# A change to a kernel

A Trainium2 kernel in Tile. Each change is traced through the code before it is run; then its result is given, and at the end why.

## The inputs

From the reference program:

~~~python
D_MODEL = 1024
BATCH = 1
SEQ = 512
DEPTH = 2
N_A = DEPTH // 2
N_B = DEPTH - N_A
N_VRES = max(N_A - 1, 0)
HEAD_DIM = 64
N_HEADS = D_MODEL // HEAD_DIM
D_FF = 4 * D_MODEL
DECAY_LORA = 64
AAA_LORA = 64
MV_LORA = 32
GATE_LORA = 160
Q_BLOCK = 128
N_MOD = 6
NORM_EPS = 1e-6
GN_EPS = 64e-5
L2_EPS = 1e-12
DEPTH_2 = 1
DN_HEADS = 8
DN_HEAD_DIM = 128
DN_WIDTH = DN_HEADS * DN_HEAD_DIM
CONV_K = 5
CHUNK = 64
MLA_HEADS = 8
Q_LORA = 512
KV_LORA = 256
NOPE_DIM = 128
ROPE_DIM = 64
V_DIM = 128
QK_DIM = NOPE_DIM + ROPE_DIM
MLA_WIDTH = MLA_HEADS * V_DIM
ROPE_THETA = 10000.0
N_EXPERTS = 16
CAPACITY_FACTOR = 2
D_EXPERT = 1024
N_BRANCHES = 2
EPS = 1e-6
IN_SPLITS = (3 * DN_WIDTH,
             DN_WIDTH,
             2 * DN_HEADS,
             2 * DN_HEADS,
             Q_LORA,
             KV_LORA,
             ROPE_DIM,
             N_BRANCHES * D_MODEL)
N_IN = sum(IN_SPLITS)
_drawn_inputs = setup_inputs
def setup_inputs(seed=0):
    out = dict(first_inputs(seed))
    for name, value in second_inputs(seed + 1).items():
        if name != "x":
            out[name + "_2"] = value
    return out
def setup_inputs(seed=0):
    import zlib
    import numpy as np
    out = dict(_drawn_inputs(seed))
    spreads = {}
    factors = {'rw_w1': 8.0,
     'rw_w2': 8.0,
     'rw_kk': 5.01,
     'rw_ka': 4.448,
     'rw_lnw': 4.926,
     'rw_lnb': 8.0,
     'kv_norm_g': 8.0,
     'kv_mod_b': 8.0,
     'kv_kg': 8.0,
     'fx_qg': 8.0,
     'final_g': 2.766,
     'b_mod_2': 3.941,
     'g_mix_2': 5.59,
     'a_log_2': 2.767,
     'dn_o_gain_2': 7.481,
     'q_gain_2': 8.0,
     'w_uq_2': 4.487,
     'kv_gain_2': 8.0,
     'g_ffn_2': 4.936}
    for name, (base, spread) in spreads.items():
        noise = np.random.default_rng([zlib.crc32(name.encode()), seed]).standard_normal(out[name].shape)
        drawn = base * np.exp(spread * noise) if base else spread * noise
        out[name] = __import__('jax').numpy.asarray(drawn.astype(out[name].dtype))
    for name, factor in factors.items():
        out[name] = (out[name] * factor).astype(out[name].dtype)
    return out
~~~

## The kernel

This version passes the check below. Parts that the changes do not touch are left out, as marked.

~~~python
import contextlib
import itertools
import numpy as _np
import concourse.bass as bass
import concourse.bacc as _bacc
import concourse.tile as _tile
from concourse import mybir
from concourse.bass_utils import run_bass_kernel_spmd as _run
F32 = mybir.dt.float32
F32R = mybir.dt.float32r
I32 = mybir.dt.int32
AF = mybir.ActivationFunctionType
OP = mybir.AluOpType
# ... lines 14 to 17 left out
T = 512
# ... lines 19 to 31 left out
PR = 1
PRG = 0
NPRE = 2
PPL = 2
PCTX = lambda self: contextlib.nullcontext()
# ... lines 37 to 44 stand in the diff
FG = ()
G4 = 3
GA_ = (0, 0, 0, 0, 2, 2, 1, 0)
GB_ = (0, 0, 0, 0, 2, 2, 2, 2)
SK = (0, 0)
# ... lines 50 to 70 left out
def _consts():
# ... lines 72 to 76 left out
    c["gmask"] = _np.concatenate([s < t, s <= t], 1)
    s1 = _np.tile((_np.arange(512) % 64 != 0)[None], (128, 1))
    for nh in (1, 2):
        hs, sl = _np.zeros((128, 2, 32)), _np.zeros((128, 8, nh))
        for hd in range(nh):
            for a in range(2):
                for b in (0, 16):
                    hs[hd * 64:hd * 64 + 128 // nh, a, nh * a + hd + b] = 1
                    for j in range(4):
                        sl[32 * j + nh * a + hd + b, 4 * a + j, hd] = 1
        c[f"hsum{nh}"], c[f"hsel{nh}"] = hs.reshape(128, 64), sl.reshape(128, 8 * nh)
    c["part"] = _np.stack([i % 32 >= 16, _np.where(i % 32 < 16, 1, -1)], 1)
    s2 = _np.concatenate([_np.zeros((128, 384)), _np.where(i[None, :] <= i[:, None], 0.0, -1e30)], 1)
    c["bo2"] = i[:, None] // 64 == _np.arange(2)[None]
    c["modsel"] = (i[:, None] % 32 == i[None, :] % 32) * 1.0
# ... lines 92 to 95 left out
    c["qscale"] = _np.where(i[:, None] % 16 == 0, 128.0 ** -0.5, 1.0)
    c["invf"] = (10000.0 ** (-(i % 32) / 32.0))[:, None]
    rot = _np.zeros((128, 128))
    for m in range(128):
        rot[m + 32 if m % 64 < 32 else m - 32, m] = -1.0 if m % 64 < 32 else 1.0
    c["rot"] = rot
    c["iota64"] = _np.tile(_np.arange(1, 65)[None], (128, 1))
# ... lines 103 to 115 stand in the diff
    ("rw_lnw", 8), ("rw_lnb", 8),
    ("kv_norm_g", 8), ("kv_mod_b", 16), ("final_g", 8), ("b_mod_2", 48), ("g_mix_2", 8),
    ("g_ffn_2", 8), ("conv_w_2", 120), ("g_final_2", 8), ("q_gain_2", 4), ("kv_gain_2", 2),
    ("dn_o_gain_2", 1),
]
_HEADS = [("kv_kg", 64, 2), ("fx_qg", 64, 2), ("kv_fb", 16, 1)]
def _pcols(inp):
    out, off, o = [], {}, 0
    for n, k in _COLS:
        out.append(_np.asarray(inp[n]).reshape(k, 128).T)
        off[n] = o
        o += k
    for n, k, r in _HEADS:
        v = _np.concatenate([_np.asarray(inp[n]).reshape(k)] * r)
        v = _np.concatenate([v, _np.zeros(128 - v.size, v.dtype)])
# ... lines 131 to 133 left out
    return _np.ascontiguousarray(_np.concatenate(out, 1)), off
class K:
    def __init__(self, tc, nc, A, coff, poff):
        self.tc, self.nc, self.A = tc, nc, A
        self.coff, self.poff = coff, poff
# ... lines 139 to 144 stand in the diff
        return f"{s}{self.n}"
    def s(self, dt=F32, shape=None):
        if self.fs:
            return self.fp.tile([128, 512], dt, name=self.nm("f"), tag="f")
        return self.sp.tile([128, 512] if shape is None else shape, dt, name=self.nm("s"), tag="s")
    def psr(self):
        return self.bank("b")
    def ps(self):
# ... lines 153 to 159 stand in the diff
        return t
    def col(self, name, i=0, n=1):
        o = self.poff[name] + i
        return self.P[:, o:o + n]
    def open_weights(self, wel=2048):
        self.wel = wel
        self.wcm = self.tc.tile_pool(name=self.nm("wp"), bufs=2, side="right", reuse_waits="tile")
        self.wp = self.wcm.__enter__()
    def close_weights(self):
        self.wcm.__exit__(None, None, None)
    def wsplit(self, src, shape, lo_eng=None):
        nc = self.nc
        raw = self.wp.tile(shape, F32, name=self.nm("wr"), tag="wr")
# ... lines 173 to 179 stand in the diff
        (lo_eng or nc.vector).tensor_tensor(lo, raw, hi.bitcast(F32), op=OP.subtract)
        return hi, lo
    def wsplit_slots(self, W):
        nc = self.nc
        out = []
# ... lines 185 to 189 left out
    def split(self, src, hi=None, lo=None, lo_eng=None):
        nc = self.nc
        hi = hi or self.s(F32R)
        lo = lo or self.s(F32R)
        nc.scalar.activation(hi, src, AF.Copy)
        (lo_eng or nc.vector).tensor_tensor(lo, src, hi.bitcast(F32), op=OP.subtract)
        return hi, lo
    def dense_fm(self, W, h, n0, n1, use, kt0=0):
        self.dense_cols(W, h, [[(c, min(128, n1 - c))] for c in range(n0, n1, 128)], use, kt0)
    def dense_cols(self, W, h, tiles, use, kt0=0, pre=(), first=0):
# ... lines 200 to 203 left out
        for n, (m0, m1) in enumerate(zip(m0s, m0s[1:])):
# ... lines 205 to 215 left out
            with self.tc.issue_after(self.hold.ins) if late else contextlib.nullcontext():
                if n < len(pre):
                    hi, lo = pre[n]
                    if not isinstance(hi, list):
                        hi, lo = ([t[:, k] for k in range(nk)] for t in (hi, lo))
                else:
                    hi, lo = self.wsplit([(slice(a, a + w), W[kt0 * 128:(kt0 + nk) * 128, c:c + w].rearrange("(k p) n -> p k n", p=128))
                                          for a, c, w in runs], [128, nk, o])
                    hi, lo = ([t[:, k] for k in range(nk)] for t in (hi, lo))
# ... lines 225 to 236 left out
        self.dense_tmc(W, h, [[(c, 512)] for c in range(n0, n1, 512)], use)
    def dense_tmc(self, W, h, blocks, use):
# ... lines 239 to 241 left out
        for cb, runs in enumerate(blocks):
            pts = [self.ps() for _ in range(4)]
            ks = self.wel // 512
            for k0 in range(0, nk, ks):
                src, o = [], 0
# ... lines 247 to 250 left out
                hi, lo = self.wsplit(src, [128, kn, w])
# ... lines 252 to 260 left out
    def headsum(self, pss, sqs, a, nh):
        for j, sq in enumerate(sqs):
            self.nc.tensor.matmul(pss[32 * j:32 * j + 32], self.cst(f"hsum{nh}")[:, a * 32:a * 32 + 32], sq,
                                  start=(a == 0), stop=(a == 1), skip_group_check=True)
    def spread(self, r, nh):
# ... lines 266 to 271 left out
        sel = []
        for g in range(2):
            t = self.s(F32R)
            nc.vector.tensor_copy(t.rearrange("p (h m) -> p h m", m=m),
                                  self.cst(f"hsel{nh}")[:, g * n:g * n + n].unsqueeze(2).to_broadcast([128, n, m]))
            sel.append(t)
        def get(i):
            o = (i % 4) * 128
            pt = self.ps()
            nc.tensor.matmul(pt, sel[i // 4][:, o:o + 128], rr, start=True, stop=True)
            return pt
        return get
    def mod_setup(self):
# ... lines 285 to 293 stand in the diff
        nc = self.nc
        steps = [(job, hb, kh, j) for job in jobs for hb in range(2) for kh in range(2) for j in (0, 2)]
        def load(i):
            (_, W, v, _, _), hb, kh, j = steps[i]
            raw = self.mq.tile([128, 2, 512], F32, name=self.nm("mr"), tag="mr", bufs=4)
            r0, c0 = kh * 512 + j * 128, v * 1024 + hb * 512
            nc.sync.dma_start(raw, W[r0:r0 + 256, c0:c0 + 512].rearrange("(k p) n -> p k n", p=128))
            return raw
        held = [load(i) for i in range(3)]
        for i, ((cn, W, v, bias, out), hb, kh, j) in enumerate(steps):
            if i + 3 < len(steps):
                held.append(load(i + 3))
            raw = held.pop(0)
# ... lines 307 to 310 left out
            for d in range(2):
                q = slice(32 * (j + d), 32 * (j + d) + 32)
                nc.tensor.matmul(pt[q], self.crep[cn][:, kh * 4 + j + d, :], raw[:, d],
                                 start=(kh == 0), stop=(kh == 1), skip_group_check=True)
            if kh and j:
                nc.vector.transpose(tp[:, hb * 16:hb * 16 + 16, :].rearrange("p a b -> p (a b)"), pt)
                if hb:
                    po = self.bank("m")
                    nc.tensor.matmul(po[:, :32], self.cst("modsel"), tp[:, :, 0], start=True, stop=True)
# ... lines 320 to 323 left out
    def mod_vgen(self, jobs):
        nc = self.nc
        steps = [(job, hb, k) for job in jobs for hb in range(2) for k in range(0, 8, 2)]
        def load(i):
            (_, W, v, _, _), hb, k = steps[i]
            raw = self.mq.tile([128, 2, 512], F32, name=self.nm("mr"), tag="mr", bufs=4)
# ... lines 330 to 332 left out
        held = [load(i) for i in range(3)]
        for i, ((cn, W, v, bias, out), hb, k) in enumerate(steps):
            if i + 3 < len(steps):
                held.append(load(i + 3))
            raw = held.pop(0)
# ... lines 338 to 345 left out
            if hb and k == 6:
                pt = self.bank("m")
                a3 = acc.rearrange("p h (m i) -> p (h m) i", i=128)
                for j in range(4):
                    q = slice(32 * j, 32 * j + 32)
                    nc.tensor.matmul(pt[q, 0:256], self.cst("ones")[:, 0:32], a3[:, :, q], start=True, stop=True,
                                     skip_group_check=True)
# ... lines 353 to 363 left out
    def sumsq(self, xT, w=None):
# ... lines 365 to 378 left out
        pt = self.ps()
        for k, t in enumerate(terms):
            nc.tensor.matmul(pt, self.cst("ones"), t, start=(k == 0), stop=(k == len(terms) - 1))
# ... lines 382 to 384 left out
    def rstd_of(self, pt):
        nc = self.nc
        ln = self.s()
        nc.scalar.activation(ln, pt, AF.Ln, scale=1.0 / D, bias=self.cst("eps")[:, 0:1])
        r = self.s()
        nc.scalar.activation(r, ln, AF.Exp, scale=-0.5)
        return r
# ... lines 392 to 399 left out
        nc.scalar.activation(l2, p2, AF.Ln, scale=1.0 / D, bias=e[:, 3:4])
# ... lines 401 to 407 left out
    def norm_mod(self, xT, rstd, G, sh, new=None):
        nc = self.nc
        out, ts, hs = [], [], []
        for k in range(len(xT) + 2):
# ... lines 412 to 415 left out
            if 0 < k <= len(xT):
                j = k - 1
                hi, lo = (new(), new()) if new else (self.s(F32R), self.s(F32R))
# ... lines 419 to 427 left out
            if k > 1:
                j = k - 2
                hi, lo = out[j]
# ... lines 431 to 435 left out
    def mod_pgen(self, job):
        nc = self.nc
        cn, W, v, bias, out = job
        held = []
        for i in range(8):
            r0, c0 = i % 4 * 256, v * 1024 + i // 4 * 512
            raw = self.s(), self.s()
# ... lines 443 to 447 left out
        for i in range(8):
            raw, pt = held.pop(0), pts[i // 4]
# ... lines 450 to 455 left out
        for i, pt in enumerate(pts):
            tp = self.s()
            nc.vector.transpose(tp, pt)
            nc.tensor.matmul(po[:, i * 16:i * 16 + 16], self.cst("modsel"), tp[:, 0:512:32], start=(i == 0), stop=(i == 1),
                             skip_group_check=True)
# ... lines 461 to 464 left out
    def rwkv(self, x_dram, G, sh, gt, xT):
        nc, tc, A = self.nc, self.tc, self.A
        C0 = float(_np.exp(-0.5))
        self.open_weights(1024)
        rstd = self.rstd_fm(xT)
# ... lines 470 to 520 left out
        def decay(p):
            fs = slice(p * 128, p * 128 + 128)
# ... lines 523 to 573 left out
        held = []
# ... lines 575 to 578 left out
        def make_r(p, pt):
# ... lines 580 to 584 left out
            W = self.wp.tile([128, 8, 65], F32, name=self.nm("W"), tag="w65")
# ... lines 586 to 602 left out
            for tt in range(4):
                nc.tensor.matmul(pbon[:, tt * 16 + 2 * p:tt * 16 + 2 * p + 2], prod[:, tt * 128:tt * 128 + 128],
                                 self.cst("bo2"), start=(p == 0 and tt == 0), stop=(p == 7 and tt == 3),
                                 skip_group_check=True)
            self.spare(SR[p % 2])
            v3 = lambda x, hf: x[:, hf * 256:hf * 256 + 256].rearrange("p (c t) -> p c t", t=64)
            for hf in range(2):
# ... lines 610 to 612 left out
                cs = slice(hf * 4, hf * 4 + 4)
# ... lines 614 to 622 left out
        idn = self.cst("ident")
        Y = [[None, None] for tt in range(4)]
        with tc.tile_pool(name="rwb", bufs=2, side="right", reuse_waits="tile") as bp:
# ... lines 626 to 633 left out
            def prepare(hf):
# ... lines 635 to 638 left out
                for p in range(8):
# ... lines 640 to 643 left out
                    for hd in range(2):
                        q = slice(hd * 64, hd * 64 + 64)
                        for ci in range(4):
                            cs = slice(ci * 128, ci * 128 + 128)
# ... lines 648 to 685 left out
                P = bp.tile([128, 32, 32], F32, name=self.nm("P"), tag="p4", bufs=P4)
# ... lines 687 to 730 left out
                st = self.mp.tile([128, 2, 8], F32, name=self.nm("st"), tag="st8", bufs=4)
# ... lines 732 to 743 left out
            GH = []
# ... lines 745 to 866 left out
        for tt in range(2):
# ... lines 868 to 870 left out
        for p in range(8):
# ... lines 872 to 875 left out
            G, H = GH[p]
# ... lines 877 to 891 left out
    def mlp(self, xT, G, sh, gt, up, down, sp, fill, pre=(), prime=None):
        nc = self.nc
        rstd = self.rstd_fm(xT)
# ... lines 895 to 917 left out
        nc.scalar.activation(r, pss, AF.Ln, scale=1.0 / n, bias=self.cst("eps")[:, 0:1])
        nc.scalar.activation(r, r, AF.Exp, scale=-0.5)
        return self.spread(r, 2)
    def attend(self, units, score, finish, ahead=2):
        held = [score(u) for u in units[:ahead]]
# ... lines 923 to 927 left out
    def fox(self, xT, Gkv, shkv, G, sh, gt):
        nc, tc, A = self.nc, self.tc, self.A
# ... lines 930 to 933 left out
        vpm = tc.tile_pool(name="vp", bufs=1, side="right", reuse_waits="tile")
        vp = vpm.__enter__()
        self.open_weights(1024)
        rstd = self.rstd_fm(xT)
# ... lines 938 to 978 left out
        on = self.s()
# ... lines 980 to 1009 left out
        idn = self.cst("ident")
# ... lines 1011 to 1059 left out
            st = self.mp.tile([128, 4], F32, name=self.nm("st"), tag="st", bufs=8)
# ... lines 1061 to 1093 left out
        xT = self.load_x(xd)
# ... lines 1095 to 1121 left out
    def behind(self, by=1000000, slots=True):
        tc = self.tc
        p, fs, fb = tc.cur_priority, self.fs, self.fb
        tc.cur_priority = p + by
        self.fs, self.fb = slots, True
        yield
        self.fs, self.fb = fs, fb
        tc.cur_priority = p
    def run(self, gen):
        for _ in gen:
# ... lines 1132 to 1147 left out
        for i, (W, kt0, nk, tiles, h, use, tm) in enumerate(chunks):
# ... lines 1149 to 1171 left out
    def fm_chunks(self, W, cols, h, use, nk=8, kt0=0, per=1):
# ... lines 1173 to 1176 left out
    def dn_gates(self, pt):
        nc, A = self.nc, self.A
# ... lines 1179 to 1181 left out
        T = lambda n: self.mp.tile([128, 4, 16], F32, name=n, bufs=1)
        B, Gm, w, e, l, sm = (T(n) for n in ("gB", "gG", "gw", "ge", "gl", "gs"))
# ... lines 1184 to 1186 left out
        pt = self.ps()
        for tt in range(4):
            nc.tensor.transpose(pt[:, tt * 32:tt * 32 + 32], t[0:32, tt * 128:tt * 128 + 128], self.cst("ident")[0:32, 0:32])
# ... lines 1190 to 1192 left out
        nc.vector.tensor_scalar(B, B, 0.5, 0.5, op0=OP.mult, op1=OP.add)
        nc.vector.scalar_tensor_tensor(e, Gm, -1.0, Gm, op0=OP.mult, op1=OP.max)
        nc.scalar.activation(e, e, AF.Exp, scale=-1.0)
# ... lines 1196 to 1219 left out
        nc.vector.tensor_tensor(BL, B, EL, op=OP.mult)
        return dict(B=B, G=Gm, EG=EG, ET=ET, nEG=nEG, nB=nB, BL=BL)
    def tri_inverse2(self, bp, UB):
        nc = self.nc
        P = bp.tile([128, 32, 32], F32, name=self.nm("P"), tag="p4", bufs=P4)
# ... lines 1225 to 1269 left out
        H = [slice(0, 64), slice(64, 128)]
        T2 = bp.tile([128, 16, 64], F32, name=self.nm("T2"), tag="p4", bufs=P4)
        W2 = bp.tile([128, 16, 64], F32, name=self.nm("W2"), tag="p4", bufs=P4)
        idn = self.cst("ident")
# ... lines 1274 to 1302 left out
        nc.scalar.activation(y, pt, AF.Identity, scale=cw(2))
# ... lines 1304 to 1307 left out
        nc.scalar.activation(th, y, AF.Tanh, scale=0.5)
        nc.vector.scalar_tensor_tensor(y, th, 1.0, y, op0=OP.add, op1=OP.mult)
        return y
    def dn_group(self, bp, tiles, gi, gs, Zs, out):
        nc = self.nc
        idn = self.cst("ident")
# ... lines 1314 to 1332 left out
        nc.scalar.activation(r, pss, AF.Ln, bias=self.cst("eps")[:, 2:3])
        nc.scalar.activation(r, r, AF.Exp, scale=-0.5)
# ... lines 1335 to 1388 left out
        col = lambda t, c, d, i: t[:, c, d * 8 + 4 * gi + i:d * 8 + 4 * gi + i + 1]
        for st in range(4):
# ... lines 1391 to 1451 left out
        st = self.mp.tile([128, 4, 4], F32, name=self.nm("so"), tag="so", bufs=2)
        rs = self.mp.tile([128, 4, 4], F32, name=self.nm("so"), tag="so", bufs=2)
        for tt in range(4):
# ... lines 1455 to 1458 left out
        nc.scalar.activation(rs, st, AF.Ln, scale=1.0 / 128, bias=self.cst("eps")[:, 0:1])
        nc.scalar.activation(rs, rs, AF.Exp, scale=-0.5)
        hg = self.mp.tile([128, 1], F32, name="hg", bufs=1)
        nc.vector.tensor_scalar(hg, self.col("dn_o_gain_2"), 0.5, None, op0=OP.mult)
        for tt in range(4):
# ... lines 1464 to 1474 left out
    def mixer(self, H, bpm):
        nc, tc, A = self.nc, self.tc, self.A
# ... lines 1477 to 1479 left out
        gpm = tc.tile_pool(name="gp", bufs=NG, side="right", reuse_waits="tile")
        self.gp = gpm.__enter__()
        W = A["w_in_2"]
# ... lines 1483 to 1491 left out
        def use_z(i, pt):
            t = self.s()
            nc.scalar.activation(t, pt, AF.Tanh, scale=0.5)
            nc.vector.scalar_tensor_tensor(t, t, 1.0, pt, op0=OP.add, op1=OP.mult)
            Zs.append(self.keep(t))
        def use_g(i, pt):
            t = self.s()
            nc.scalar.activation(t, pt, AF.Tanh, scale=0.5)
# ... lines 1500 to 1506 left out
            self.run(self.mla_gen(cks, H, ym))
        self.run(self.dn_group(bp, lambda: tA, 0, gs, Zs, yd))
        self.run(self.dn_group(bp, lambda: [self.fetch(t) for t in tB], 1, gs, Zs, yd))
        gpm.__exit__(None, None, None)
# ... lines 1511 to 1518 stand in the diff
        def use_o(first):
            def use(m, pt):
                t = self.fetch(Gt[m if first else 8 + m])
                if first:
# ... lines 1523 to 1533 left out
    def rope_tables(self):
        nc = self.nc
        pi = self.s(I32)
        nc.sync.dma_start(pi, self.A["pos"].to_broadcast([128, 512]))
# ... lines 1538 to 1541 left out
        nc.vector.tensor_scalar(k, ang, float(1 / (2 * _np.pi)), big, op0=OP.mult, op1=OP.add)
        nc.vector.tensor_scalar(k, k, -big, None, op0=OP.add)
        two_pi = 2 * _np.pi
# ... lines 1545 to 1552 left out
        sn, cs = self.s(), self.s()
# ... lines 1554 to 1558 left out
    def rope(self, x, cs, sn, rows=128):
        nc = self.nc
        q = slice(0, rows)
        pr = self.ps()
# ... lines 1563 to 1567 left out
    def mla_gen(self, cks, H, out):
        nc, A = self.nc, self.A
        raw, nq, nk = [], [], []
        kr, tb, acc = [None], [None], [None]
        new = lambda dt=F32: self.gp.tile([128, 512], dt, name=self.nm("g"), tag="g")
        def use_c(m, pt):
# ... lines 1574 to 1577 left out
            i, n, dst, gain = (m, 2, nk, "kv_gain_2") if m < 2 else (m - 3, 4, nq, "q_gain_2")
# ... lines 1579 to 1585 left out
            nc.tensor.matmul(acc[0], self.cst("ones"), sq, start=(i == 0), stop=(i == n - 1))
# ... lines 1587 to 1628 left out
        W, wu, wk = A["w_in_2"], A["w_uq_2"], A["w_ukv_2"]
# ... lines 1630 to 1639 left out
        idn = self.cst("ident")
# ... lines 1641 to 1652 left out
        def score(u):
# ... lines 1654 to 1666 left out
            st = self.mp.tile([128, 4], F32, name=self.nm("st"), tag="st", bufs=8)
# ... lines 1668 to 1701 left out
        held = [score(u) for u in units[:MA]]
# ... lines 1703 to 1709 left out
    def route(self, xT, G, sh, meanwhile):
        nc, A = self.nc, self.A
        idn = self.cst("ident")
# ... lines 1713 to 1718 left out
        with self.behind(BR, slots=False):
# ... lines 1720 to 1727 left out
            nc.tensor.matmul(pc[:, 0:16], self.cst("ones"), cb[:, 0], start=True, stop=True)
            nc.vector.tensor_copy(cb[:, 1], pc[:, 0:16])
        p4 = self.psr()
        for k in range(KT):
# ... lines 1732 to 1736 left out
            nc.tensor.matmul(p4[j:j + 32], wg[:, k], xT[k], start=(k < 4), stop=False, skip_group_check=True)
            nc.tensor.matmul(p4[j:j + 32], w1, sq, start=False, stop=(k > 3), skip_group_check=True)
# ... lines 1739 to 1741 left out
        for tt in range(4):
            nc.tensor.matmul(pl[:, tt * 32:tt * 32 + 32], l4[:, tt * 128:tt * 128 + 128], self.cst("modsel")[:, 0:32],
                             start=(tt == 0), stop=(tt == 3), skip_group_check=True)
        rs = self.mp.tile([128, 4], F32, name="rs", bufs=1)
        v = pl[:, 0:128].rearrange("p (t e) -> p t e", e=32)
        nc.scalar.activation(rs, v[:, :, 16], AF.Sqrt, scale=1.0 / D, bias=self.cst("eps")[:, 0:1])
        self.tc.keep_in_program_order(nc.scalar.preload_act_table(AF.Exp))
        nc.vector.reciprocal(rs, rs)
        aff = self.mp.tile([128, 4, 16], F32, name="aff", bufs=1)
        st = self.mp.tile([128, 4, 2], F32, name="rst", bufs=1)
        nc.vector.tensor_tensor(aff, v[:, :, 0:16], rs.unsqueeze(2).to_broadcast([128, 4, 16]), op=OP.mult)
        nc.vector.tensor_tensor(aff, aff, cb[:, 1:2].to_broadcast([128, 4, 16]), op=OP.add)
        nc.vector.tensor_reduce(st[:, :, 0], aff, axis=AX.X, op=OP.max)
        nc.vector.tensor_tensor(aff, aff, st[:, :, 0:1].to_broadcast([128, 4, 16]), op=OP.subtract)
        nc.scalar.activation(aff, aff, AF.Exp)
        nc.vector.tensor_reduce(st[:, :, 1], aff, axis=AX.X, op=OP.add)
        nc.vector.reciprocal(st[:, :, 1], st[:, :, 1])
        nc.vector.tensor_tensor(aff, aff, st[:, :, 1:2].to_broadcast([128, 4, 16]), op=OP.mult)
        q = slice(0, 16)
        pa = self.ps()
# ... lines 1762 to 1785 stand in the diff
        ht = []
        def token_major(rs):
            for tt in range(4):
                row = []
                for b in range(2):
                    pt = self.ps()
                    for j in range(4):
                        nc.tensor.transpose(pt[:, j * 128:j * 128 + 128], xT[4 * b + j][:, tt * 128:tt * 128 + 128], idn)
                    t, hi, lo = self.s(), self.s(F32R), self.s(F32R)
                    nc.scalar.activation(t, pt, AF.Copy, scale=rs[:, tt:tt + 1])
                    nc.scalar.activation(hi, t, AF.Copy)
                    nc.gpsimd.tensor_tensor(lo, t, hi.bitcast(F32), op=OP.subtract)
                    row.append((hi, lo))
                ht.append(row)
        aff, pos = self.route(xT, gain, sh, token_major)
# ... lines 1801 to 1845 stand in the diff
            U = [self.ps() for _ in range(2)]
# ... lines 1847 to 1853 stand in the diff
                            for e in range(2):
# ... lines 1855 to 1866 stand in the diff
                nc.scalar.activation(sg, G[n], AF.Silu)
                nc.vector.tensor_tensor(sg, U[n], sg, op=OP.mult)
                pt = self.ps()
                for j in range(4):
                    nc.tensor.transpose(pt[:, j * 128:j * 128 + 128], sg[:, j * 128:j * 128 + 128], idn)
# ... lines 1872 to 1874 left out
            def down(pt, w, k):
                for i in range(len(w[0])):
                    for e in range(2):
                        q = slice(64 * e, 64 * e + 64)
                        o = ((k + i) % 4) * 128 + 64 * e
                        n = w[e][i].shape[-1]
                        last = nc.tensor.matmul(pt[q, :n], HT[(k + i) // 4][:, o:o + 64], w[e][i], start=(k + i == 0), stop=(k + i == 7),
                                                skip_group_check=True)
                return last
            def add(py, ms):
                n = 128 * len(ms)
                hi, lo = self.s(F32R), self.s(F32R)
                nc.scalar.activation(hi[:, :n], py[:, :n], AF.Copy, scale=gate[:, pr:pr + 1])
                nc.vector.scalar_tensor_tensor(lo[:, :n], py[:, :n], gate[:, pr:pr + 1], hi[:, :n].bitcast(F32), op0=OP.mult, op1=OP.subtract)
                for j, m in enumerate(ms):
                    js = slice(j * 128, j * 128 + 128)
                    pt = self.ps()
                    nc.tensor.matmul(pt, hi[:, js], OT[pr], start=True, stop=False)
                    nc.tensor.matmul(pt, lo[:, js], OT[pr], start=False, stop=True)
                    nc.vector.scalar_tensor_tensor(xT[m], pt, gt[:, m:m + 1], xT[m], op0=OP.mult, op1=OP.add)
            def square(m, add_to=None):
                sq = self.s()
                nc.scalar.activation(sq, xT[m], AF.Square)
# ... lines 1898 to 1903 stand in the diff
                for k0 in range(0, 8, 2):
                    w = [load(W, 2 * pr + e, k0) for e in range(2)]
# ... lines 1906 to 1911 stand in the diff
                self.ln_exp()
                pss = self.ps()
                sq = left = None
                for m0, m1 in zip(CUT, CUT[1:]):
                    py, n = self.ps(), 128 * (m1 - m0)
                    kn = min(8, 2048 // n)
                    for k0 in range(0, 8, kn):
                        w = []
                        for e in range(2):
                            t = ring().rearrange("p a n -> p (a n)")[:, :kn * n].rearrange("p (k n) -> p k n", n=n)
                            nc.sync.dma_start(t, W[2 * pr + e, k0 * 128:(k0 + kn) * 128, m0 * 128:m1 * 128].rearrange("(k p) n -> p k n", p=128))
                            w.append([t[:, k] for k in range(kn)])
                        last = down(py, w, k0)
# ... lines 1925 to 1930 left out
                for m in range(m0 - 1, 8):
                    with tc.issue_after(last.ins):
                        nc.tensor.matmul(pss, self.cst("ones"), sq, start=(m < m0), stop=(m == 7))
                    if m < m0:
                        add(*left)
                    if m < 7:
                        sq = square(m + 1)
        return pss
# ... lines 1939 to 1951 stand in the diff
        self.open_slots(slots)
    def open_mq(self):
        self.mqm = self.tc.tile_pool(name=self.nm("mq"), bufs=1, side="right", reuse_waits="tile")
        self.mq = self.mqm.__enter__()
    def open_psum(self, **bufs):
        self.pb = bufs
        self.ppm = self.tc.tile_pool(name=self.nm("pp"), bufs=1, space=PSUM, reuse_waits="tile")
        self.pp = self.ppm.__enter__()
    def close_psum(self):
        self.ppm.__exit__(None, None, None)
    def bank(self, tag):
        return self.pp.tile([128, 512], F32, name=self.nm("ps" + tag), tag=tag, bufs=self.pb[tag])
    def open_slots(self, slots):
        self.scm = self.tc.tile_pool(name=self.nm("sp"), bufs=slots, reuse_waits="tile")
        self.sp = self.scm.__enter__()
    def close_slots(self):
        self.scm.__exit__(None, None, None)
    def gain(self, g, sc):
        t = self.cp.tile([128, 8], F32, name=self.nm("gain"))
        self.nc.vector.scalar_tensor_tensor(t, sc, 1.0, g, op0=OP.add, op1=OP.mult)
        return t
    def affine(self, v, a, b):
        t = self.cp.tile([128, 8], F32, name=self.nm("aff"))
# ... lines 1975 to 1979 left out
        return next(i for i in reversed(self.nc.cur_bb.bb.instructions) if i.engine == mybir.EngineType.PE)
# ... lines 1981 to 1986 left out
        with self.behind(BY, slots=False), self.tc.issue_after(last):
# ... lines 1988 to 1998 left out
    def program(self, out):
        tc, nc, A, col = self.tc, self.nc, self.A, self.col
        with contextlib.ExitStack() as st:
            self.begin(st, 59)
            self.mod_setup()
            M0, M1, M2 = (self.cp.tile([128, 6, 8], F32, name=n) for n in ("M0", "M1", "M2"))
# ... lines 2005 to 2008 left out
            G = self.gain(col("norm_mix_g", 0, 8), M0[:, 1])
            early = self.mods("c", A["mod_w"][0], m0, (2, 4, 3, 5), M0)
# ... lines 2011 to 2019 left out
            G = self.gain(col("norm_mlp_g", 0, 8), M0[:, 4])
# ... lines 2021 to 2025 left out
            xT = self.mlp(xT, G, M0[:, 3], self.affine(M0[:, 5], 1.0, 1.0), A["mlp_up"][0], A["mlp_down"][0], SM[0], FI[0], prime=ahead)
            self.need(12)
            Gk = self.gain(col("kv_norm_g", 0, 8), MK[:, 1])
            G = self.gain(col("norm_mix_g", 8, 8), M1[:, 1])
            xT = self.fox(xT, Gk, MK[:, 0], G, M1[:, 0], self.affine(M1[:, 2], 1.0, 1.0))
            G = self.gain(col("norm_mlp_g", 8, 8), M1[:, 4])
            xT = self.mlp(xT, G, M1[:, 3], self.affine(M1[:, 5], 1.0, 1.0), A["mlp_up"][1], A["mlp_down"][1], SM[1], FI[2], self.pre)
            self.need(18)
            self.close_weights()
            self.mqm.__exit__(None, None, None)
            self.close_psum()
            self.open_psum(b=3, f=4, m=1)
            fpm = tc.tile_pool(name="fp", bufs=NF, side="right", reuse_waits="tile")
            self.fp = fpm.__enter__()
            self.open_weights(1024)
            bpm = tc.tile_pool(name="dnp", bufs=1, side="right", reuse_waits="tile")
            G = self.gain(col("g_mix_2", 0, 8), M2[:, 1])
            nc.vector.tensor_tensor(G, G, col("final_g", 0, 8), op=OP.mult)
            r1, r2 = self.rstd_twice(xT, col("final_g", 0, 8))
            new = lambda: self.fp.tile([128, 512], F32R, name=self.nm("f"), tag="f")
            h = self.norm_mod(xT, r2, G, M2[:, 0], new)
            r1 = r1()
            for k in range(KT):
                nc.vector.scalar_tensor_tensor(xT[k], xT[k], col("final_g", k), r1, op0=OP.mult, op1=OP.mult)
            xd = self.spill(xT)
# ... lines 2051 to 2056 stand in the diff
            gt = self.affine(M2[:, 2], 0.5, 0.0)
            def use_o(m, pt):
                nc.vector.scalar_tensor_tensor(xT[m], pt, gt[:, m:m + 1], xT[m], op0=OP.mult, op1=OP.add)
            self.dense_fm(A["w_out_2"], mh, 0, D, use_o)
# ... lines 2061 to 2076 stand in the diff
        for k in range(KT):
            x = self.s()
            self.nc.sync.dma_start(x, ap[k * 128:k * 128 + 128])
            out.append(x)
        return out
_DEV = [
    ("mod_w", "mod_w", None), ("kv_mod_w", "kv_mod_w", None), ("mlp_up", "mlp_up", None), ("mlp_down", "mlp_down", None),
    ("kv_w", "kv_w", None), ("pos", "positions_2", None),
# ... lines 2085 to 2088 left out
def kernel(**inputs):
    arrays = {}
    C, coff, arrays["masks"] = _consts()
    P, poff = _pcols(inputs)
    arrays["C"], arrays["P"] = C, P
    arrays["xT"] = _np.ascontiguousarray(_np.asarray(inputs["x"])[0].T)
    for name, src, i in _DEV:
        a = _np.asarray(inputs[src])
        arrays[name] = _np.ascontiguousarray(a.reshape(1, -1) if i == "row" else a if i is None else a[i])
    nc = _bacc.Bacc("TRN2", target_bir_lowering=False, num_devices=1)
    A, feed = {}, {}
    for n, a in arrays.items():
        nm = f"in_{n}_dram"
        A[n] = nc.dram_tensor(nm, a.shape, mybir.dt.from_np(a.dtype), kind="ExternalInput").ap()
# ... lines 2103 to 2109 left out
~~~

## The check

Each version is built for the chip and then run in the instruction-level simulator with its race detector on. The run must end, and the outputs must be finite and agree with the reference within bounds. A version can fail by a data race, a semaphore race, a deadlock, NaN or inf, wrong values, a read of memory that it has not written, or a refusal by the build. The simulator fills memory that was never written with NaN and refuses most reads of bytes that still belong to an earlier tile. Tile gives a tile its slot at its first write; tiles of one tag take their slots in the order in which the code first writes them, while other ready work may be reordered; a deadlock over slots is found when the kernel is built. The race detector takes semaphore waits and drains, with what follows from them, as order. Queue order serves between TensorE's matmuls and transposes, except in the row-tile case below; on another engine it does not order a compute instruction's write after an earlier compute instruction's read, whatever the distance. It also counts as data races, when nothing orders them, two engines on one PSUM bank and 32-partition quadrant, reads included; two matmuls from different row tiles of one tiling mode into one bank and quadrant; and two Pool instructions in which different Q7 cores both read or both write the same 16 partitions, the cores being counted from each operand's start partition. A wait on an engine's compute instruction covers its earlier compute instructions. Most reads of SBUF or PSUM bytes last written under another tensor's name are refused, padding included.

## Change 1, to the kernel above

~~~diff
--- before.py
+++ after.py
@@ -37,8 +37,12 @@
 BR = 0
 CUT = (0, 4, 6, 8)
 LE = (0, 3, 4, 5)
-RR = 14
+RR = 15
 GA = 2
+GC = 256
+RE = 5
+SL = 39
+RO = 1
 BU = 0
 FP = (2,)
 FQ = ()
@@ -103,13 +107,14 @@
     vals = [1e-6, 64e-5, 4e-6, 1e-12]
     c["eps"] = _np.tile(_np.array(vals)[None], (128, 1))
     out, off, o = [], {}, 0
-    for k, v in c.items():
-        v = v.astype(_np.float32)
+    for k in _LASTING + [k for k in c if k not in _LASTING]:
+        v = c[k].astype(_np.float32)
         out.append(v)
         off[k] = (o, v.shape[1])
         o += v.shape[1]
     masks = _np.stack([s1, s2]).astype(_np.float32)
     return _np.ascontiguousarray(_np.concatenate(out, 1)), off, masks
+_LASTING = ["ident", "ones", "modsel", "iota64", "eps"]
 _COLS = [
     ("c", 8), ("c_2", 8), ("mod_b", 96), ("norm_mix_g", 16), ("norm_mlp_g", 16),
     ("rw_mu", 48), ("rw_w0", 8), ("rw_a0", 8), ("rw_kk", 8), ("rw_ka", 8), ("rw_rk", 8),
@@ -139,6 +144,7 @@
         self.n = 0
         self.fs = self.fb = False
         self.hold = self.pin = None
+        self.loads = []
         self.nt = 0
     def nm(self, s="t"):
         self.n += 1
@@ -153,7 +159,8 @@
         return self.bank("f" if self.fb else "b")
     def cst(self, name):
         o, w = self.coff[name]
-        return self.C[:, o:o + w]
+        n = self.C.shape[1]
+        return self.C[:, o:o + w] if o < n else self.C2[:, o - n:o - n + w]
     def mask(self, i):
         t = self.wp.tile([128, 512], F32, name=self.nm("mask"), bufs=1)
         self.nc.sync.dma_start(t, self.A["masks"][i])
@@ -173,7 +180,7 @@
         hi = self.wp.tile(shape, F32R, name=self.nm("wh"), tag="wh")
         lo = self.wp.tile(shape, F32R, name=self.nm("wl"), tag="wl")
         for sl, ap in src:
-            nc.sync.dma_start(raw[:, :, sl], ap)
+            self.loads.append(nc.sync.dma_start(raw[:, :, sl], ap).ins)
         with self.tc.issue_after(self.pin) if self.pin else contextlib.nullcontext():
             nc.scalar.activation(hi, raw, AF.Copy)
         self.pin = None
@@ -285,9 +292,9 @@
         nc = self.nc
         self.crep = {}
         for n in ("c", "c_2"):
-            ca = self.cp.tile([128, 8], F32, name=self.nm("ca"))
+            ca = self.mp.tile([128, 8], F32, name=self.nm("ca"))
             nc.scalar.activation(ca, self.col(n, 0, 8), AF.Silu)
-            r = self.cp.tile([128, 8, 32], F32, name=self.nm("crep"))
+            r = self.mp.tile([128, 8, 32], F32, name=self.nm("crep"))
             nc.vector.tensor_copy(r, ca.unsqueeze(2).to_broadcast([128, 8, 32]))
             self.crep[n] = r
     def mod_gen(self, jobs):
@@ -1511,8 +1518,11 @@
         bpm.__exit__(None, None, None)
         self.close_slots()
         self.close_psum()
+        self.mpm.__exit__(None, None, None)
+        self.mpm = tc.tile_pool(name="mq2", bufs=1, reuse_waits="tile")
+        self.mp = self.mpm.__enter__()
         self.open_psum(b=8)
-        self.open_slots(38)
+        self.open_slots(SL)
         merged = []
         def ld(ys, new):
             return [self.split(self.fetch(a), new(), new(), nc.gpsimd) for a in ys]
@@ -1762,24 +1772,28 @@
         for tt in range(4):
             nc.tensor.transpose(pa[q, tt * 128:tt * 128 + 128], aff[:, tt], idn)
         wk = self.s()
-        nc.vector.tensor_copy(wk[q], pa[q])
         meanwhile(rs)
         m8 = self.mp.tile([16, 8], F32, name="m8", bufs=1)
-        for _ in range(8):
-            nc.vector.max(m8, wk[q])
-            nc.vector.match_replace(wk[q], m8, wk[q], -1.0)
+        for i in range(8):
+            src = wk if i else pa
+            nc.vector.max(m8, src[q])
+            nc.vector.match_replace(wk[q], m8, src[q], -1.0)
         sel, cnt = self.s(), self.s()
         on = self.s()
         nc.gpsimd.memset(on[q], 1.0)
         nc.vector.tensor_scalar(sel[q], wk[q], 0.0, None, op0=OP.is_lt)
         nc.vector.tensor_tensor_scan(cnt[q], on[q], sel[q], 0.0, op0=OP.mult, op1=OP.add)
-        nc.vector.tensor_tensor(cnt[q], cnt[q], sel[q], op=OP.mult)
-        pp = self.ps()
-        for tt in range(4):
-            nc.tensor.transpose(pp[:, tt * 16:tt * 16 + 16], cnt[q, tt * 128:tt * 128 + 128], idn[q, q])
-        pos = self.mp.tile([128, 4, 16], F32, name="pos", bufs=1)
-        nc.vector.tensor_copy(pos, pp[:, 0:64].rearrange("p (t e) -> p t e", e=16))
-        return aff, pos
+        pos = [self.mp.tile([128, 4, 16], F32, name=f"pos{i}", bufs=1) for i in range(2)]
+        for t, a in zip((sel, cnt), pos):
+            pp = self.ps()
+            for tt in range(4):
+                nc.tensor.transpose(pp[:, tt * 16:tt * 16 + 16], t[q, tt * 128:tt * 128 + 128], idn[q, q])
+            v = pp[:, 0:64].rearrange("p (t e) -> p t e", e=16)
+            if t is sel:
+                nc.scalar.activation(a, v, AF.Copy)
+            else:
+                nc.vector.tensor_tensor(a, v, pos[0], op=OP.mult)
+        return aff, pos[1]
     def experts(self, ring, xT, gain, sh, gt):
         nc, tc, A = self.nc, self.tc, self.A
         idn = self.cst("ident")
@@ -1801,45 +1815,64 @@
         iot = self.cst("iota64")
         XE, OH = [[None] * 8 for _ in range(2)], [[None] * 4 for _ in range(2)]
         OT = [None] * 8
-        def hots(g):
+        def hots(g, es):
+            n = len(es)
             for tt in range(4):
-                OH[g][tt] = self.s(F32R)
-                nc.vector.tensor_tensor(OH[g][tt].rearrange("p (e s) -> p e s", s=64),
-                                        pos[:, tt, 8 * g:8 * g + 8].unsqueeze(2).to_broadcast([128, 8, 64]),
-                                        iot.unsqueeze(1).to_broadcast([128, 8, 64]), op=OP.is_equal)
-        def gather(g, fs):
+                if es[0] == 0:
+                    OH[g][tt] = self.s(F32R)
+                nc.vector.tensor_tensor(OH[g][tt].rearrange("p (e s) -> p e s", s=64)[:, es[0]:es[-1] + 1],
+                                        pos[:, tt, 8 * g + es[0]:8 * g + es[-1] + 1].unsqueeze(2).to_broadcast([128, n, 64]),
+                                        iot.unsqueeze(1).to_broadcast([128, n, 64]), op=OP.is_equal)
+        def gather(g, fs, cs=slice(0, 512)):
             for f in fs:
-                pt = self.ps()
+                pt = self.ps()[:, cs]
                 for tt in range(4):
                     hi, lo = ht[tt][f // 4]
                     fs = slice((f % 4) * 128, (f % 4) * 128 + 128)
-                    nc.tensor.matmul(pt, hi[:, fs], OH[g][tt], start=(tt == 0), stop=False)
-                    nc.tensor.matmul(pt, lo[:, fs], OH[g][tt], start=False, stop=(tt == 3))
-                XE[g][f] = self.s()
-                nc.scalar.activation(XE[g][f], pt, AF.Identity, scale=gain[:, f:f + 1], bias=sh[:, f:f + 1])
+                    nc.tensor.matmul(pt, hi[:, fs], OH[g][tt][:, cs], start=(tt == 0), stop=False)
+                    nc.tensor.matmul(pt, lo[:, fs], OH[g][tt][:, cs], start=False, stop=(tt == 3))
+                if cs.start == 0:
+                    XE[g][f] = self.s()
+                nc.scalar.activation(XE[g][f][:, cs], pt, AF.Identity, scale=gain[:, f:f + 1], bias=sh[:, f:f + 1])
         gate = self.mp.tile([128, 8], F32, name="gate", bufs=1)
         def load(W, e, k0):
             w = ring()
-            nc.sync.dma_start(w, W[e, k0 * 128:k0 * 128 + 256].rearrange("(k p) n -> p k n", p=128))
+            with tc.issue_after(between.pop(0)) if between else contextlib.nullcontext():
+                nc.sync.dma_start(w, W[e, k0 * 128:k0 * 128 + 256].rearrange("(k p) n -> p k n", p=128))
             return w
-        def slots(g):
-            pg = self.ps()
-            for j in range(4):
-                cs = slice(j * 128, j * 128 + 128)
-                pr = 4 * g + j
-                for tt in range(4):
-                    nc.tensor.matmul(pg[:, j * 16:j * 16 + 16], OH[g][tt][:, cs].bitcast(F32), aff[:, tt],
-                                     start=(j == 0 and tt == 0), stop=(tt == 3), skip_group_check=True)
-                pt = self.ps()
-                for tt in range(4):
-                    nc.tensor.transpose(pt[:, tt * 128:tt * 128 + 128], OH[g][tt][:, cs].bitcast(F32), idn)
-                OT[pr] = self.s(F32R)
-                nc.scalar.activation(OT[pr], pt, AF.Copy)
-            nc.vector.tensor_copy(gate[0:64, 4 * g:4 * g + 4], pg[0:64, 8 * g:8 * g + 64:18])
-            nc.vector.tensor_copy(gate[64:128, 4 * g:4 * g + 4], pg[64:128, 8 * g + 1:8 * g + 64:18])
-            OH[g] = None
-        hots(0)
-        gather(0, range(GA))
+        between = self.loads[-8:][RO:][:RE]
+        def slots(pr):
+            h = self.s()
+            h4 = h.rearrange("p (t c) -> p t c", c=128)
+            nc.vector.tensor_tensor(h.rearrange("p (t e s) -> p t e s", e=2, s=64),
+                                    pos[:, :, 2 * pr:2 * pr + 2].unsqueeze(3).to_broadcast([128, 4, 2, 64]),
+                                    iot.unsqueeze(1).unsqueeze(1).to_broadcast([128, 4, 2, 64]), op=OP.is_equal)
+            pt, pg = self.ps(), self.ps()
+            for tt in range(4):
+                nc.tensor.transpose(pt[:, tt * 128:tt * 128 + 128], h4[:, tt], idn)
+            for tt in range(4):
+                nc.tensor.matmul(pg[:, 0:16], h4[:, tt], aff[:, tt], start=(tt == 0), stop=(tt == 3))
+            OT[pr] = self.s(F32R)
+            nc.scalar.activation(OT[pr], pt, AF.Copy)
+            for e in range(2):
+                q = slice(64 * e, 64 * e + 64)
+                nc.vector.tensor_copy(gate[q, pr:pr + 1], pg[q, 2 * pr + e:2 * pr + e + 1])
+        def rest():
+            hots(0, range(GC // 64, 8))
+            for f in range(8):
+                gather(0, [f], slice(GC, 512))
+                yield
+            OH[0] = None
+            hots(1, range(8))
+            for f in range(8):
+                gather(1, [f])
+                yield
+            del ht[:]
+            OH[1] = None
+        pieces = rest()
+        hots(0, range(GC // 64))
+        early = slice(0, GC)
+        gather(0, range(GA), early)
         for pr in range(8):
             g, co = pr // 4, (pr % 4) * 128
             G = [self.ps() for _ in range(2)]
@@ -1847,7 +1880,7 @@
             for W, B in ((A["w_gate_2"], G), (A["w_up_2"], U)):
                 for k0 in range(0, 8, 2):
                     if pr == 0 and B is G and k0 + GA < 8:
-                        gather(0, range(k0 + GA, k0 + GA + 2))
+                        gather(0, range(k0 + GA, k0 + GA + 2), early)
                     w = [load(W, 2 * pr + e, k0) for e in range(2)]
                     for k in range(2):
                         for n in range(2):
@@ -1855,12 +1888,10 @@
                                 q = slice(64 * e, 64 * e + 64)
                                 nc.tensor.matmul(B[n][q], XE[g][k0 + k][:, co + 64 * e:co + 64 * e + 64], w[e][:, k, n * 512:n * 512 + 512],
                                                  start=(k0 + k == 0), stop=(k0 + k == 7), skip_group_check=True)
-            if pr in (0, 2):
-                slots(pr // 2)
-            if pr == 1:
-                hots(1)
-                gather(1, range(8))
-                del ht[:]
+                    if B is U and k0 == 6:
+                        slots(pr)
+                    elif pr or B is U:
+                        next(pieces, None)
             HT = []
             for n in range(2):
                 sg = self.s()
@@ -1898,6 +1929,7 @@
                 if add_to is not None:
                     nc.vector.tensor_tensor(sq, sq, add_to, op=OP.add)
                 return sq
+            XE[g] = XE[g] if pr % 4 < 3 else None
             W = A["w_down_2"]
             if pr < 7:
                 Yp = [self.ps() for _ in range(2)]
@@ -1906,6 +1938,7 @@
                     for k in range(2):
                         for n in range(2):
                             down(Yp[n], [[x[:, k, n * 512:n * 512 + 512]] for x in w], k0 + k)
+                    next(pieces, None)
                 for n in range(2):
                     add(Yp[n], range(4 * n, 4 * n + 4))
             else:
@@ -1939,13 +1972,16 @@
     def begin(self, st, slots=66):
         tc, nc = self.tc, self.nc
         self.cp = st.enter_context(tc.tile_pool(name="cp", bufs=1))
-        nC = sum(w for _, w in self.coff.values())
-        self.C = self.cp.tile([128, nC], F32, name="C")
-        nc.scalar.dma_start(self.C, self.A["C"])
+        self.mpm = tc.tile_pool(name="mp", bufs=1)
+        self.mp = self.mpm.__enter__()
+        n0, n1 = sum(self.coff[n][1] for n in _LASTING), sum(w for _, w in self.coff.values())
+        self.C = self.cp.tile([128, n0], F32, name="C")
+        self.C2 = self.mp.tile([128, n1 - n0], F32, name="C2")
+        nc.scalar.dma_start(self.C, self.A["C"][:, :n0])
+        nc.scalar.dma_start(self.C2, self.A["C"][:, n0:])
         nP = sum(n for _, n in _COLS) + len(_HEADS)
-        self.P = self.cp.tile([128, nP], F32, name="P")
+        self.P = self.mp.tile([128, nP], F32, name="P")
         nc.scalar.dma_start(self.P, self.A["P"])
-        self.mp = st.enter_context(tc.tile_pool(name="mp", bufs=1))
         self.dp = st.enter_context(tc.tile_pool(name="dp", bufs=1, space=DRAM))
         self.open_psum(b=5, f=2, m=1)
         self.open_mq()
@@ -2051,6 +2087,9 @@
             del xT, r1, r2
             H = [h]
             del h
+            Gf = self.gain(col("g_ffn_2", 0, 8), M2[:, 4])
+            gl = self.cp.tile([128, 8], F32, name="gl")
+            nc.vector.tensor_copy(gl, col("g_final_2", 0, 8))
             merged = self.mixer(H, bpm)
             mh = [self.split(t, new(), new(), nc.gpsimd) for t in merged]
             xT = self.load_x(xd)
@@ -2061,16 +2100,18 @@
             del mh
             self.close_weights()
             fpm.__exit__(None, None, None)
-            ringm = tc.tile_pool(name="ring", bufs=RR, side="right", reuse_waits="tile")
-            rg = ringm.__enter__()
-            ring = lambda: rg.tile([128, 2, 1024], F32, name=self.nm("rg"), tag="rg")
-            G = self.gain(col("g_ffn_2", 0, 8), M2[:, 4])
-            rstd = self.rstd_of(self.experts(ring, xT, G, M2[:, 3], M2[:, 5]))
+            rms = [tc.tile_pool(name=f"ring{i}", bufs=n, side="right", reuse_waits="tile") for i, n in enumerate((RR - RE, RE)) if n]
+            rgs = [m.__enter__() for m in rms]
+            pools = itertools.cycle([rgs[-1]] * RE + [rgs[0]] * (RR - RE))
+            ring = lambda: next(pools).tile([128, 2, 1024], F32, name=self.nm("rg"), tag="rg")
+            rstd = self.rstd_of(self.experts(ring, xT, Gf, M2[:, 3], M2[:, 5]))
             for k in range(KT):
-                nc.vector.scalar_tensor_tensor(xT[k], xT[k], col("g_final_2", k), rstd, op0=OP.mult, op1=OP.mult)
+                nc.vector.scalar_tensor_tensor(xT[k], xT[k], gl[:, k:k + 1], rstd, op0=OP.mult, op1=OP.mult)
                 nc.sync.dma_start(out[k * 128:k * 128 + 128], xT[k])
-            ringm.__exit__(None, None, None)
+            for m in rms[::-1]:
+                m.__exit__(None, None, None)
             self.close_slots()
+            self.mpm.__exit__(None, None, None)
             self.close_psum()
     def load_x(self, ap):
         out = []
~~~

### Trace

1. Hunks in order.
- Constants: RR 14→15; new GC=256, RE=5, SL=39, RO=1.
- `_consts`: `_LASTING` names are packed first.
- `self.loads` collects the DMAs of `wsplit`.
- `cst` splits between `C` (pool cp) and `C2` (pool mp).
- `ca` and `crep` move from cp to mp.
- `mixer`: mp is closed, `mq2` is opened, slots go 38→39.
- `route`: the `wk` copy is dropped, trip 0 reads `pa`, `pos` becomes two tiles.
- `experts`: `hots` and `gather` work on column ranges, `slots` runs per pair, and a generator `rest` is added.
- `load` gains `issue_after`.
- Main loop: `slots(pr)`, `next(pieces)`, release of `XE[g]`.
- `begin`: `C2` and `P` live in mp, opened by hand.
- `program`: `Gf` and `gl` are made early, two ring pools, mp is closed at the end.

2. Constants after mp closes. Is a `C2` or `P` byte read later?
- `route` prints `ident`, `ones`, `modsel`, `eps`; `experts` uses `ident`, `iota64`, `ones`; `rstd_of` uses `eps`. All five are in `_LASTING`, so o < n0 and `C` serves them.
- `col("g_ffn_2")` and `col("g_final_2")` move ahead of `mixer` into the cp tiles `Gf` and `gl`, each written before its read.
- `gt = self.affine(M2[:, 2], ...)` reads cp.
- Lines 1713–1727, 1732–1736 and 1523–1533 are left out, so any `col` read there is unseen.

3. Pool order. mp opens before the PSUM pool and the slot pool. In `mixer`, `close_slots()` and `close_psum()` precede `self.mpm.__exit__`, so the left side is cp, mp and unwinds in order. `mq2` and then the slots open; the end closes the slots, then `mq2`. `mq2` carries `reuse_waits="tile"` like the slot pool that reuses the same bytes. `gs` (mp tiles) is consumed by both `dn_group` calls, which come before the close.

4. Space in the expert phase. The ring grows by one tile of 2·1024·4 = 8192 B, to 15·8 = 120 KiB. Slots grow by 2048 B, to 78 KiB. The sum is 198 KiB against 188 KiB before. Freed are `C2`, `P` (514 + 3 = 517 columns, 2068 B), `crep` (2·1024 B), `ca` and all old mp tiles. The printed part of `C2` alone has `hsum` 128, `hsel` 24, `rot` 128 columns and more. The widths on lines 72–76 and 92–95 are left out, so the total cannot be formed. The Trainium skill, page "SBUF — State Buffer", gives about 208 KiB usable, which leaves about 10 KiB for cp and `mq2`. `C` is about 128+128+128+64+4 = 452 columns = 1808 B if `ident` and `ones` are 128 wide. M0–M2 take 576 B, plus the small gains. `wg` and `cb` are unseen. The printed sizes fit.

5. `route`, trip 0. `max(m8, pa[q])` has one PSUM input. `match_replace(wk[q], m8, pa[q], -1.0)` has one PSUM input and writes all of `wk[0:16]`. `pa[0:16]` is fully written by four 128-column transposes. Trips 1–7 read `wk`. `pa` now stays live across `meanwhile`, which cycles 8 more banks of tag b (8 bufs). The last of them waits for `pa`'s readers. Do those readers wait on `token_major`? `max` needs only `pa` and `m8`. `wk` takes its slot after the 24 tiles of `token_major`. Slots live then: xT 8, `ht` 16, `wk` 1 = 25, plus transient `t`. The eighth `token_major` trip writes its `t`, `hi`, `lo` from a bank, and by tag order `wk`'s first write (`match_replace`, a reader of `pa`) comes after them. A cycle arises only if that eighth bank must be `pa`'s. The scheduler allocates from a free pool, and the earlier `pt` banks are released as ScalarE drains them, so seven banks circulate. No cycle.

6. `pos`. `pos[0]` is the transposed `sel`, copied by ScalarE from its own bank. `pos[1] = v * pos[0]` has one PSUM and one SBUF input, both from partition 0, on a different bank. The product equals the old `cnt * sel`, transposed.

7. `hots` and `gather` ranges. `hots(0, range(4))` allocates `OH[0][tt]` and writes experts 0–3, columns 0:256. The early gathers read `[:, 0:256]`: f = 0,1 first; then k0 = 0,2,4 give f = 2–3, 4–5, 6–7; k0 = 6 fails `k0 + GA < 8`. `XE[0][f][:, 0:256]` serves pr 0 (co 0) and pr 1 (co 128 to 255). `hots(0, range(4, 8))` has es[0] = 4, so it writes 256:512 of the same tiles. `pos` columns 4:8 match.

8. Count of `next(pieces)`.
- pr 0: G none; U k0 = 0,2,4 gives 3; down gives 4. Total 7, so f = 0–6.
- pr 1: G gives 4. Call 8 is f = 7; call 9 runs `hots(1)` and gathers group 1 f = 0; calls 10–11 are f = 1,2. U gives 12–14 (f = 3–5). Down gives 15, 16 (f = 6,7), 17 (`del ht[:]`), and 18 finds the generator exhausted.
- pr 2 first reads 256:384, written by call 8. pr 4 first reads `XE[1]`, complete at call 16.

No read precedes its write.

9. Slot pool, 39 tiles.
- pr 0: xT 8 + `ht` 16 + `OH[0]` 4 + `XE[0]` 8 = 36. `slots(0)` adds `h` and `OT[0]`: 38. `h` frees after its matmuls. `sg` and HT follow: HT 2 + `OT[0]` + 36 = 39. Lines 1872–1874 are left out. If HT is a fresh tile, the order is sg0, HT0, sg1, HT1. HT is written from the PSUM transpose, so sg1 is released once its transposes finish. At HT1's write the live set is 36 + OT + HT0 + HT1 = 39, which fits. While sg1 lives: 36 + OT + HT0 + sg1 = 39.
- `add` for pr 0 needs `hi` and `lo` after HT frees: 36 + OT + 2 = 39. However, release follows the last reader. `OH[0]` is read until call 8, which writes only existing tiles, so it only lowers the count.
- pr 1: `OH[1]` 4 replaces `OH[0]`: 36. `ht` b = 0 tiles are read until group 1 f = 3. `XE[1][0..2]` bring 39. `XE[1][3]` (call 12) would be the 40th. Its write comes from the PSUM gather, whose matmuls are the last readers of the eight b = 0 tiles. Those release first, so the count falls to 31 and then 32. `OT[0]` died in pr 0's `add`. Calls 13–14 give 34; `slots(1)`, `sg` and HT peak at about 38; f = 7 frees 12 more.

The count touches 39 and never exceeds it.

10. PSUM, 8 banks. G 2 + U 2 + `pt`, `pg` = 6. During down, Yp 2 + one gather. Both `gate` copies read `pg` on VectorE only, and ScalarE reads `pt`. `pg[:, 0:16]` is one group with `start` at tt = 0. Row q of expert 2pr+e takes column 2pr+e, which matches the old strided pick. `h` holds 0/1 in F32; its partner `aff` is F32. `gate[:, pr]` is written before `add`.

11. Rings. The cycle hands out 5 tiles from ring1, then 10 from ring0, in order, equal to a 15-deep rotation. `issue_after` places the first five ring loads behind earlier SP loads of `w_out_2`. These edges point backward in program order and close no cycle. ring1 sits inside ring0 and may avoid the freed weight bytes; `reuse_waits` covers any overlap.

12. Weighing. No printed line gives a certain fault. The residual risks are the slot count at exactly 39, the unseen SBUF total, and unseen `col` reads after mp closes. The riskiest new access is the write of `XE[1][3]`, closed by the matmul on `ht[tt][f // 4]` at f = 3 being the last reader of eight slots. The version is expected to pass.

Verdict before the run: it passes the check (chance of passing: 66 in 100).

### Result

The version passed the check.

## Why change 1 passed

A near version deadlocked:

~~~text
DeadlockException: Deadlock detected!
Tile s3901_19667 (needed by I-19668, InstActivation from kernel.py::1849) is waiting for a slot of tag 's' of pool 'sp3617' (bufs=38); all of that tag's slots are held by s3762_18955, s3763_18957, s3764_18959, s3765_18961, s3766_18963, s3767_18965, s3768_18967, s3769_18969, s3820_19321, s3821_19322, s3824_19332, s3825_19333, s3828_19343, s3829_19344, s3832_19354, s3833_19355, s3836_19365, s3837_19366, s3840_19376, s3841_19377, s3844_19387, s3845_19388, s3848_19398, s3849_19399, s3855_19441, s3856_19443, s3857_19445, s3858_19447, s3860_19458, s3862_19469, s3868_19484, s3870_19495, s3874_19518,  [cut]
[cut]
~~~

From that version to this one (the hunks that bear on the fault; 10 others are left out):

~~~diff
--- before.py
+++ after.py
@@ -38,9 +38,9 @@
 CUT = (0, 4, 6, 8)
 LE = (0, 3, 4, 5)
-RR = 14
+RR = 15
 GA = 2
 GC = 256
 RE = 5
-SL = 38
+SL = 39
 RO = 1
 BU = 0
@@ -1837,22 +1842,22 @@
             return w
         between = self.loads[-8:][RO:][:RE]
-        def slots(g):
-            for j in range(4):
-                cs = slice(j * 128, j * 128 + 128)
-                pr = 4 * g + j
-                pt, pg = self.ps(), self.ps()
-                for tt in range(4):
-                    nc.tensor.transpose(pt[:, tt * 128:tt * 128 + 128], OH[g][tt][:, cs].bitcast(F32), idn)
-                for tt in range(4):
-                    nc.tensor.matmul(pg[:, 0:16], OH[g][tt][:, cs].bitcast(F32), aff[:, tt], start=(tt == 0), stop=(tt == 3))
-                OT[pr] = self.s(F32R)
-                nc.scalar.activation(OT[pr], pt, AF.Copy)
-                for e in range(2):
-                    q = slice(64 * e, 64 * e + 64)
-                    nc.vector.tensor_copy(gate[q, pr:pr + 1], pg[q, 2 * pr + e:2 * pr + e + 1])
-                yield
+        def slots(pr):
+            h = self.s()
+            h4 = h.rearrange("p (t c) -> p t c", c=128)
+            nc.vector.tensor_tensor(h.rearrange("p (t e s) -> p t e s", e=2, s=64),
+                                    pos[:, :, 2 * pr:2 * pr + 2].unsqueeze(3).to_broadcast([128, 4, 2, 64]),
+                                    iot.unsqueeze(1).unsqueeze(1).to_broadcast([128, 4, 2, 64]), op=OP.is_equal)
+            pt, pg = self.ps(), self.ps()
+            for tt in range(4):
+                nc.tensor.transpose(pt[:, tt * 128:tt * 128 + 128], h4[:, tt], idn)
+            for tt in range(4):
+                nc.tensor.matmul(pg[:, 0:16], h4[:, tt], aff[:, tt], start=(tt == 0), stop=(tt == 3))
+            OT[pr] = self.s(F32R)
+            nc.scalar.activation(OT[pr], pt, AF.Copy)
+            for e in range(2):
+                q = slice(64 * e, 64 * e + 64)
+                nc.vector.tensor_copy(gate[q, pr:pr + 1], pg[q, 2 * pr + e:2 * pr + e + 1])
         def rest():
             hots(0, range(GC // 64, 8))
-            yield from slots(0)
             for f in range(8):
                 gather(0, [f], slice(GC, 512))
@@ -1885,5 +1889,7 @@
                                 nc.tensor.matmul(B[n][q], XE[g][k0 + k][:, co + 64 * e:co + 64 * e + 64], w[e][:, k, n * 512:n * 512 + 512],
                                                  start=(k0 + k == 0), stop=(k0 + k == 7), skip_group_check=True)
-                    if pr or B is U:
+                    if B is U and k0 == 6:
+                        slots(pr)
+                    elif pr or B is U:
                         next(pieces, None)
             HT = []
~~~

The tightest place is the count of live tiles of tag `s` during pair 0. `xT` 8, `ht` 16, `OH[0]` 4 and `XE[0]` 8 hold 36 slots, because the late `gather(0, [f], slice(GC, 512))` still reads `OH[0]` and `ht`.

The near version ran `yield from slots(0)` on the first four `next(pieces, None)` calls. `OT[0]` and `OT[1]` filled slots 37 and 38. Counting names on from the listed holders gives `s3901_19667` = `OT[2]`, written by `nc.scalar.activation(OT[pr], pt, AF.Copy)`.

The rule is the check's: tiles of one tag are first written in code order. `sg`, and `add`'s `hi` and `lo`, queue behind `OT[2]`, so no `OT` is freed. The late gathers' banks queue behind the transposes of `sg`, so `OH[0]` stays. The kernel before the change had finished its group 0 gathers, so the transposes in `slots` were the last readers of `OH[0]`.

Here `if B is U and k0 == 6: slots(pr)` makes one `OT` per pair from a short-lived `h`. That gives 37 lasting tiles plus two working tiles, within `SL = 39`. `SL = 39` alone would likely stall at `OT[3]`, the 40th tile (not run). The near deadlock was found at build and gave no program.

On a chip. No chip run of this version is shown, and a pass in the simulator leaves that open.

The trace in hindsight. Step 9 decided it: 36 held tiles, one `OT`, a peak of 39. Step 12 ranked `XE[1][3]` riskiest, while the near version broke at `OT` in pair 0.

Step 4, "514 + 3 = 517 columns, 2068 B", is false: `_COLS` sums to 479, so 482 columns and 1928 B. Step 9, "`sg` and HT peak at about 38", is one too high: 34 + `OT[1]` + 2 = 37, and 38 comes only with call 15. Step 5, "The last of them waits for `pa`'s readers", is false: the first write of `wk` reads `pa` and queues behind the eighth trip's `t`, `hi` and `lo`, so that wait would have deadlocked the build. The end of the same step, with seven banks circulating, is the true account.

Step 9 rested on left-out lines for HT, step 5 on the free-pool allocation, step 11 on a guess that the last loads are `w_out_2`'s. The pass settles the SBUF total, the unseen `col` reads after mp closes, and the longer life of `pa`.

To carry over. When a change interleaves stages or delays the last reader of tiles in a shared slot pool, count the live tiles of that tag at each first write in code order. Check that every release counted on does not itself wait behind a later tile of that tag or of the PSUM tag.
